# A change to a kernel

A Trainium2 kernel in Tile. Each change is traced through the code before it is run; then its result is given, and at the end why.

## The inputs

From the reference program:

~~~python
D_MODEL = 1024
BATCH = 1
SEQ = 256
DEPTH = 2
ATTN_HEADS = 8
ATTN_KV_HEADS = 2
ATTN_HEAD_DIM = D_MODEL // ATTN_HEADS
ATTN_WIDTH = ATTN_HEADS * ATTN_HEAD_DIM
ATTN_KV_WIDTH = ATTN_KV_HEADS * ATTN_HEAD_DIM
ATTN_ROT_DIM = ATTN_HEAD_DIM // 4
IDX_HEADS = 8
IDX_DIM = 64
IDX_ROT_DIM = IDX_DIM // 4
INDEX_TOPK = 256
Q_BLOCK = 128
ROPE_THETA = 500000.0
GDN_HEADS = 8
GDN_DK = 128
GDN_DV = 128
GDN_QK_WIDTH = GDN_HEADS * GDN_DK
GDN_WIDTH = GDN_HEADS * GDN_DV
GDN_QKV_WIDTH = 2 * GDN_QK_WIDTH + GDN_WIDTH
CONV_K = 4
CHUNK = 64
N_BRANCH = 2
NORM_EPS = 1e-6
IN_SPLITS = [
    ATTN_WIDTH,
    ATTN_KV_WIDTH,
    ATTN_KV_WIDTH,
    ATTN_WIDTH,
    IDX_HEADS * IDX_DIM,
    IDX_DIM,
    IDX_HEADS,
    GDN_QKV_WIDTH,
    GDN_WIDTH,
    GDN_HEADS,
    GDN_HEADS,
    N_BRANCH * D_MODEL,
]
IN_COLS = sum(IN_SPLITS)
IN_SPLIT_IDX = [sum(IN_SPLITS[:i + 1]) for i in range(len(IN_SPLITS) - 1)]
MEM_LEN = 256
MAX_GROUPS = 8
N_BRANCHES = 4
MLA_HEADS = 4
def setup_inputs(seed=0):
    out = dict(first_inputs(seed))
    for name, value in second_inputs(seed + 1).items():
        if name != "x":
            out[name + "_2"] = value
    return out
def setup_inputs(seed=0):
    import zlib
    import numpy as np
    out = dict(_drawn_inputs(seed))
    spreads = {}
    factors = {'norm_gain': 2.796,
     'gdn_norm_gain': 5.653,
     'idx_k_gain': 6.153,
     'final_gain': 2.843,
     'mem_2': 6.915,
     'mla_q_norm_2': 8.0,
     'mla_w_qb_2': 4.566,
     'mla_kv_norm_2': 8.0,
     'mla_w_kvb_2': 3.063,
     'fox_forget_bias_2': 4.296,
     'w_mem_kv_2': 6.401}
    for name, (base, spread) in spreads.items():
        noise = np.random.default_rng([zlib.crc32(name.encode()), seed]).standard_normal(out[name].shape)
        drawn = base * np.exp(spread * noise) if base else spread * noise
        out[name] = __import__('jax').numpy.asarray(drawn.astype(out[name].dtype))
    for name, factor in factors.items():
        out[name] = (out[name] * factor).astype(out[name].dtype)
    return out
~~~

## The kernel

This version passes the check below. Parts that the changes do not touch are left out, as marked.

~~~python
import math
from contextlib import ExitStack
import numpy as np
import concourse.bass as bass
import concourse.tile as tile
from concourse import mybir
from concourse.masks import make_identity
F32 = mybir.dt.float32
F32R = mybir.dt.float32r
I32 = mybir.dt.int32
AF = mybir.ActivationFunctionType
OP = mybir.AluOpType
AX = mybir.AxisListType
PSUM = bass.MemoryType.PSUM
P = 128
D = 1024
NEG = -1.0e30
FILL = -3.0e38
TAKEN = -3.3e38
EPS = 1e-6
LN_EPS = 1e-5
ALPHA = 4.0 ** 0.25
AHEAD = 100
EARLY = 3
ORDER_DSA = """qi*2 q0*2 q1*2 kv*2 s0*4 s1*4 a00*4 a01*4 a10*4 a11*4"""
ORDER_LP = "c*17 lp*5"
ORDER_INV = "inv*6 v*9"
ORDER_GDN = "gdn*9 z*9"
ORDER = """mla mq mq mla sqk sqk mem0 sqk mem1 sqk mla mem0 mem0 mla0 fqk mem1 mem1 mla1 stick fqk mla0 mla0 fqk
 mla1 mla1 fqk fqk bias fv stick fox0 gz fox1 stick gz fox0 fox0 fox1 fox1"""
def _freqs():
    return [(base ** (-np.arange(0, rot, 2) / rot)).astype(np.float32)
            for base, rot in ((500000.0, 32), (500000.0, 16), (10000.0, 32))]
def _plan():
    ar = np.arange
    pad = lambda n: np.full(n, -1)
    plan = {}
    def group(name, l, key, cols, kt=8, sub=None):
        n = len(cols)
        per = max(1, 1024 // n) if sub is None else sub
        pieces = [(k, min(per, kt - k), cols) for k in range(0, kt, per)]
        chunks, cur, size = [], [], 0
        for p in pieces:
            w = p[1] * n
            if size + w > 2048:
                chunks.append(cur)
                cur, size = [], 0
            cur.append(p)
            size += w
        chunks.append(cur)
        plan[key] = [(name, l, c) for c in chunks]
    def cols_b(name, l, key, cols, kt=8):
        tiles = [(0, kt, cols[i:i + P]) for i in range(0, len(cols), P)]
        plan[key] = [(name, l, tiles[i:i + 2]) for i in range(0, len(tiles), 2)]
# ... lines 55 to 71 left out
    c_q, c_kv, k_r, sq, sk, sv, fq, fk, fv, ff, mq, gz, mr = [ar(o[i], o[i + 1]) for i in range(13)]
    h4 = ar(4)[:, None] * 128
    for l in range(2):
        group("w_in_2", l, ("cq", l), np.concatenate([c_q, k_r, ff]))
        group("w_in_2", l, ("ckv", l), np.concatenate([c_kv, sv]))
        group("mla_w_qb_2", l, ("qb", l), ar(384), kt=3)
        group("mla_w_kvb_2", l, ("kvb", l),
              np.concatenate([(h4 + ar(64)).ravel(), (h4 + 64 + ar(64)).ravel()]), kt=2)
        cols_b("w_in_2", l, ("mq", l), mq)
        cols_b("w_in_2", l, ("sqk", l), np.concatenate([sq, sk]))
        cols_b("w_in_2", l, ("fqk", l), np.concatenate([fq, fk, mr]))
        group("w_in_2", l, ("fv", l), fv)
        for j in range(2):
            group("w_in_2", l, ("gz", j, l), gz[512 * j:512 * j + 512])
        group("w_out_2", l, ("wo2", l), ar(1024))
        for n in range(4):
            plan["mu", n, l] = [("w_merge_up_2", l, [(0, 1, ar(1024 * n, 1024 * n + 1024))])]
            plan["wb", n, l] = [(("w_branch_2", n), l, [(0, 2, ar(512)), (0, 2, ar(512, 1024))])]
        cols_b("w_mem_kv_2", l, ("mk", l), ar(256))
        group("w_mem_kv_2", l, ("mv", l), ar(256, 512))
    return plan
def _place(plan):
    at, where = 0, {}
    for key, chunks in plan.items():
        where[key] = []
        for _, _, pieces in chunks:
            f = sum(nk * len(c) for _, nk, c in pieces)
            where[key].append((at, f))
            at += P * f
    return where, at
_PLAN = _plan()
_WHERE, _TOTAL = _place(_PLAN)
def drive(steps, order, keep=()):
    for w in order.split():
        n, _, r = w.partition("*")
        for _ in range(int(r or 1)):
            next(steps[n], None)
    for n, g in steps.items():
        assert n in keep or next(g, None) is None, n
class Kernel:
    def __init__(self, tc, ctx, a, out, stop=4, dump=None):
# ... lines 113 to 115 left out
        pool = lambda name, bufs, **kw: ctx.enter_context(tc.tile_pool(name=name, bufs=bufs, **kw))
# ... lines 117 to 123 left out
        self.dram = pool("dram", 1, space=bass.MemoryType.DRAM)
        self.pm = pool("pm", 4, space=PSUM)
        self.ps = pool("ps", 4, space=PSUM)
    def dbg(self, name, ap):
        if name in self.dump:
            self.nc.sync.dma_start(self.dump[name], ap)
    def fetch(self, key, pools=None):
        nc = self.nc
        got = []
        rawp, hip = pools or (self.raw, self.hl)
        w = self.a["wall"]
        with self.tc.high_priority(offset=self.ahead):
            for (name, l, pieces), (at, f) in zip(_PLAN[key], _WHERE[key]):
                p0 = 0
                for k, nk, cols in pieces:
                    n = nk * len(cols)
                    raw = rawp.tile([P, 1024], F32, name="raw")[:, :n]
                    nc.sync.dma_start(raw, bass.AP(tensor=w.tensor, offset=w.offset + at + P * p0, ap=[[n, P], [1, n]]))
                    hi = hip.tile([P, 1024], F32R, name="hi")[:, :n]
                    lo = hip.tile([P, 1024], F32R, name="lo")[:, :n]
                    nc.scalar.activation(hi, raw, AF.Copy)
                    nc.vector.tensor_tensor(lo, raw, hi.bitcast(F32), op=OP.subtract)
                    v = lambda t: t.rearrange("p (k c) -> p k c", k=nk)
                    got.append((k, nk, len(cols), v(hi), v(lo)))
                    p0 += n
        return got
    def mm3(self, ps, ah, al, wh, wl, first, last):
        m = self.nc.tensor.matmul
        m(ps, ah, wh, start=first, stop=False)
        m(ps, ah, wl, start=False, stop=False)
        m(ps, al, wh, start=False, stop=last)
    def proj_a(self, key, aT, kt=8):
        got = self.fetch(key)
        n = got[0][2]
        ps = [self.pm.tile([P, 512], F32, name="pm")[:, :n] for _ in range(2)]
        for g in got:
            for t in range(2):
                self.piece(ps[t], aT, t, g, kt)
        return ps
    def piece(self, ps, aT, t, g, kt):
        k, nk, _, wh, wl = g
        s = slice(t * P, t * P + P)
        for i in range(nk):
            self.mm3(ps, aT[0][:, k + i, s], aT[1][:, k + i, s], wh[:, i], wl[:, i], k + i == 0, k + i == kt - 1)
    def proj_t(self, keys, aT, kt=8, pools=None):
        got = [self.fetch(k, pools) for k in keys]
        out = [[], []]
        for t in range(2):
            for g in got:
                ps = self.pm.tile([P, 512], F32, name="pm")[:, :g[0][2]]
                for x in g:
                    self.piece(ps, aT, t, x, kt)
                out[t].append(ps)
        return [list(p) for p in zip(*out)]
    def proj_o(self, key, aT):
        got = self.fetch(key)
        ps = [[self.pm.tile([P, 512], F32, name="pm") for _ in range(2)] for _ in range(2)]
        c = [slice(0, 512), slice(512, 1024)]
        def go(gs, t, j):
            for k, _, _, wh, wl in gs:
                s = slice(t * P, t * P + P)
                self.mm3(ps[t][j], aT[0][:, k, s], aT[1][:, k, s], wh[:, 0, c[j]], wl[:, 0, c[j]], k == 0, k == 7)
# ... lines 186 to 193 left out
    def proj_b(self, key, aT):
        ah, al = aT
        for k, nk, _, wh, wl in self.fetch(key):
            ps = self.pm.tile([P, 512], F32, name="pm")[:, :256]
            for i in range(nk):
                self.mm3(ps, wh[:, i], wl[:, i], ah[:, i], al[:, i], i == 0, i == nk - 1)
            yield ps
    def rsqrt(self, dst, src, n):
        v = self.nc.vector
        y = self.tiny.tile([P, 32], F32, name="rs_y")[:, :n]
        if n == 1:
            h = self.tiny.tile([P, 1], F32, name="rs_h")
            q = self.tiny.tile([P, 1], F32, name="rs_q")
# ... lines 207 to 212 left out
        w = self.tiny.tile([P, 32], F32, name="rs_w")[:, :n]
# ... lines 214 to 218 left out
    def small(self, n, name):
        return self.tiny.tile([P, n], F32, name=name)
# ... lines 221 to 238 left out
    def transposes(self, srcs, out_p=P):
        ps = self.ps.tile([P, 4, P], F32, name="ps")
        for i, s in enumerate(srcs):
            self.nc.tensor.transpose(ps[:out_p, i], s, self.ident)
        return ps
    def split(self, ps, hi, lo):
        self.nc.scalar.activation(hi, ps, AF.Copy)
        self.nc.vector.tensor_tensor(lo, ps, hi.bitcast(F32), op=OP.subtract)
    def to_act(self, src, t, aT, kt=8):
        for k in range(0, kt, 4):
            n = min(4, kt - k)
            ps = self.transposes([src[:, (k + i) * P:(k + i + 1) * P] for i in range(n)])
            s = (slice(None), slice(k, k + n), slice(t * P, t * P + P))
            self.split(ps[:, :n], aT[0][s], aT[1][s])
    def act_tiles(self, pool, kt=8, tag="h"):
        return (pool.tile([P, kt, 256], F32R, name=tag + "_hi"), pool.tile([P, kt, 256], F32R, name=tag + "_lo"))
    def wide(self, src, n):
        return bass.AP(tensor=src.tensor, offset=src.offset, ap=[[0, P], [1, n]])
    def start(self):
        nc = self.nc
        self.x = self.xp.tile([P, 2, D], F32, name="x")
        for t in range(2):
            nc.sync.dma_start(self.x[:, t], self.a["x"][t])
        self.ident = self.c.tile([P, P], F32, name="ident")
        make_identity(nc, self.ident)
    def setup(self):
# ... lines 265 to 267 left out
        def load(name, shape, src, pool=c1):
            t = pool.tile(shape, F32, name=name)
            nc.gpsimd.dma_start(t, src)
            return t
        wide = self.wide
        ones = self.ones = c.tile([P, P], F32, name="ones")
        v.memset(ones, 1.0)
        self.up = c.tile([P, P], F32, name="up")
        g.affine_select(out=self.up, in_=ones, pattern=[[1, P]], compare_op=OP.is_ge, fill=0.0, base=0,
                        channel_multiplier=-1)
        self.ntri = c.tile([P, P], F32, name="ntri")
        v.tensor_scalar(self.ntri, ones, -1.0, None, op0=OP.mult)
        self.nones = c.tile([P, P], F32, name="nones")
# ... lines 281 to 283 left out
        self.m8 = c.tile([P, 256], F32, name="m8")
        v.tensor_scalar(self.m8[:, :P], self.up, -8.0, None, op0=OP.mult)
        v.memset(self.m8[:, P:], -8.0)
        self.cm = c.tile([P, 256], F32, name="cm")
# ... lines 288 to 290 left out
        self.Y0 = c1.tile([P, 16, 32], F32, name="Y0")
# ... lines 292 to 297 left out
        pos = c1.tile([P, 2, 2], I32, name="pos")
        nc.gpsimd.dma_start(pos, a["pos"])
        fr = load("freq", [P, 40], wide(a["freq"], 40))
        posf = c1.tile([P, 2, 2], F32, name="posf")
        v.tensor_copy(posf, pos)
        ang = c1.tile([P, 2, 2, 40], F32, name="ang")
# ... lines 304 to 306 left out
        TWO_PI = 2 * math.pi
        n = c1.tile([P, 2, 40], F32, name="ang_n")
# ... lines 309 to 327 left out
        sc = c1.tile([P, 2, 2, 40], F32, name="sincos")
        nc.scalar.activation(sc, ang, AF.Sin)
        self.ropes = []
        for lo, n in ((0, 16), (16, 8), (24, 16)):
            cr = c if lo == 24 else c1
            cc = cr.tile([P, 2, 2 * n], F32, name=f"cos{lo}")
            ss = cr.tile([P, 2, 2 * n], F32, name=f"sin{lo}")
# ... lines 335 to 351 left out
    def gains(self, pool, src, n, tag="gain"):
        t = pool.tile([P, n], F32, name=tag)
        self.nc.sync.dma_start(t, self.wide(src, n))
        return t
    def rope(self, x, table, heads, pool):
        cc, ss, n = table
        v = self.nc.vector
        tmp = pool.tile([P, 2, heads, 2 * n], F32, name="rope_t")
        b = lambda t: t.unsqueeze(2).to_broadcast([P, 2, heads, t.shape[-1]])
        v.tensor_tensor(tmp[..., :n], x[..., n:], b(ss[:, :, :n]), op=OP.mult)
        v.tensor_tensor(tmp[..., n:], x[..., :n], b(ss[:, :, n:]), op=OP.mult)
        v.tensor_tensor(x, x, b(cc), op=OP.mult)
        v.tensor_tensor(x, x, tmp, op=OP.add)
    def rms_rows(self, x, n, t_sum):
        m = t_sum.shape[-1]
        r = self.small(32, "rms_r")[:, :m]
        self.nc.vector.tensor_scalar(r, t_sum, 1.0 / n, EPS, op0=OP.mult, op1=OP.add)
        self.rsqrt(r, r, m)
        return r
    def norm_x(self, pool, gain, inplace=False):
        nc = self.nc
        gain = self.gains(pool, gain, D)
        for t in range(2):
            s2 = self.small(2, "nx_s2")
            ss = self.small(1, "nx_ss")
            h = pool.tile([P, D], F32, name=f"hrow{t}")
# ... lines 378 to 386 left out
    def scoped(self, name, bufs=1, side="left"):
        return self.tc.tile_pool(name=name, bufs=bufs, side=side, reuse_waits="tile")
    def layer1(self, l):
        v, hT = self.nc.vector, self.aT
# ... lines 391 to 395 left out
        with self.scoped("lay") as lay, self.scoped("mix", 2) as mx, ExitStack() as left:
            self.ya = lay.tile([P, 2, D], F32, name="ya")
            self.wb = lay.tile([P, 2, D], F32, name="wb")
            self.kq1 = lay.tile([P, 8, 2, P], F32, name="kq1")
            self.front(l, hT, lay)
            with self.scoped("cv", 2, "right") as cv:
                with self.scoped("kq", 1, "right") as kqp:
                    self.kq0 = kqp.tile([P, 8, 2, P], F32, name="kq0")
# ... lines 404 to 424 left out
    def front(self, l, hT, lay):
        nc, v = self.nc, self.nc.vector
        ps, self.ps_qi = self.proj_t([("x0", l), ("qi", l)], hT)
        x0 = lay.tile([P, 2, 152], F32, name="x0")
# ... lines 429 to 431 left out
        junk = lay.tile([P, 64], F32, name="ki_j")
# ... lines 433 to 440 left out
        self.kiT = lay.tile([P, 256], F32, name="kiT")
        pt = self.transposes([x0[:, t, :128] for t in range(2)])
        nc.scalar.activation(self.kiT, pt[:, :2].rearrange("p a b -> p (a b)"), AF.Copy)
        self.wi = lay.tile([P, 2, 8], F32, name="wi")
        v.tensor_scalar(self.wi, x0[:, :, 128:136], 8.0 ** -0.5 * 64.0 ** -0.5, None, op0=OP.mult)
        self.beta = be = lay.tile([P, 2, 8], F32, name="beta")
# ... lines 447 to 452 left out
        self.g = lay.tile([P, 2, 8], F32, name="g")
        v.tensor_tensor(self.g, sp.rearrange("p (t h) -> p t h", t=2),
                        self.nea[:, l].unsqueeze(1).to_broadcast([P, 2, 8]), op=OP.mult)
        pg = self.ps.tile([P, 4, P], F32, name="ps")
# ... lines 457 to 459 left out
        gcT = lay.tile([16, P], F32, name="gcT")
        nc.scalar.activation(gcT, pg[:16, 1], AF.Copy)
        self.gcd = self.dram.tile([16, P], F32, name="gcd")
        nc.gpsimd.dma_start(self.gcd, gcT)
        self.gc = lay.tile([P, 2, 8], F32, name="gc")
        gcv = self.gc.rearrange("p t h -> p (t h)")
        v.tensor_copy(gcv, pg[:, 0, :16])
        self.ngc = lay.tile([P, 2, 8], F32, name="ngc")
        v.tensor_scalar(self.ngc, self.gc, -1.0, None, op0=OP.mult)
        self.egc = lay.tile([P, 2, 8], F32, name="egc")
        nc.scalar.activation(self.egc, self.gc, AF.Exp)
    def dsa_steps(self, l, hT, dp, dr):
        nc, v = self.nc, self.nc.vector
        qT = dp.tile([P, 8, 256], F32, name="qT")
        kT = dp.tile([P, 2, 256], F32, name="kT")
        va = dp.tile([P, 2, 256], F32, name="va")
        qiT = dp.tile([P, 4, 256], F32, name="qiT")
        masks = [dp.tile([P, P * (t + 1)], F32, name=f"madd{t}") for t in range(2)]
        def turn(src, dst, nb):
            for b in range(0, nb, 2):
                pt = self.transposes([src[:, t, (b + i) * P:(b + i + 1) * P] for i in range(2) for t in range(2)])
                nc.scalar.activation(dst[:, b:b + 2].rearrange("p b t -> p (b t)"),
                                     pt.rearrange("p a b -> p (a b)"), AF.Copy)
        def proj(key):
            ps = self.ps_qi if key == "qi" else self.proj_a((key, l), hT)
            rows = dr.tile([P, 2, 512], F32, name="rows")
# ... lines 486 to 500 left out
        def index(t):
            nk = P * (t + 1)
            sc = dr.tile([P, 256], F32, name="sc")[:, :nk]
            per = 4 // (t + 1)
            for h0 in range(0, 8, 2 * per):
                pts = [self.ps.tile([P, 4, P], F32, name="ps").rearrange("p a b -> p (a b)") for _ in range(2)]
# ... lines 507 to 511 left out
                for o in range(2):
                    rl = dr.tile([P, 512], F32, name="relu")
# ... lines 514 to 535 left out
        def att(t, kv):
            def out(po, rden):
                y = self.ya[:, t, kv * 512:kv * 512 + 512].rearrange("p (h d) -> p h d", h=4)
                for h in range(4):
                    nc.scalar.activation(y[:, h], po[:, h], AF.Copy, scale=rden[:, h:h + 1])
            yield from self.attend(t, [qT[:, kv * 4 + i] for i in range(4)], [kT[:, kv]] * 4, [masks[t]] * 4,
                                   P ** -0.5, [va[:, :, kv * P:kv * P + P]] * 4, P, dr, out)
        steps = {k: proj(k) for k in ("qi", "q0", "q1", "kv")}
# ... lines 544 to 548 left out
    def logits(self, groups, q, k, nk):
        tiles = [self.ps.tile([P, 4, P], F32, name="ps").rearrange("p a b -> p (a b)") for _ in groups]
        for i in range(len(groups[0])):
            for g, hs in enumerate(groups):
                self.nc.tensor.matmul(tiles[g][:, i * nk:i * nk + nk], q(hs[i]), k(hs[i]), start=True, stop=True)
        return [(hs, [t[:, i * nk:i * nk + nk] for i in range(len(hs))]) for hs, t in zip(groups, tiles)]
    def attend(self, t, q, k, add, scale, val, dv, rp, out):
        nc, v = self.nc, self.nc.vector
        nk = P * (t + 1)
        p = rp.tile([P, 4, 256], F32, name="p")
# ... lines 559 to 570 left out
    def weigh(self, nt, p, val, dv, den, rp, out):
        nc, v = self.nc, self.nc.vector
        rden = self.small(4, "at_r")
        v.reciprocal(rden, den)
        pT = rp.tile([P, 2, 4, P], F32, name="pT")
        for kt in range(nt):
            pt = self.transposes([p[:, h, kt * P:kt * P + P] for h in range(4)])
            if kt:
                v.tensor_copy(pT[:, kt], pt)
            else:
                nc.scalar.activation(pT[:, kt], pt, AF.Copy)
        yield
        po = self.ps.tile([P, 4, P], F32, name="ps")
        for h in range(4):
            for kt in range(nt):
                nc.tensor.matmul(po[:, h, :dv], pT[:, kt, h], val[h][:, kt], start=kt == 0, stop=kt == nt - 1)
        out(po[:, :, :dv], rden)
        yield
    def gdn_kq(self, l, hT, cv, lay):
        nc, v = self.nc, self.nc.vector
        self.kqs = lay.tile([P, 2, 8, 2], F32, name="kqs")
        for i, ps in enumerate(self.conv_silu(l, hT, cv, range(16))):
# ... lines 593 to 598 left out
            if h % 2:
                pt = self.transposes(pair)
                sq = cv.tile([P, P], F32, name="sq")
# ... lines 602 to 605 left out
        kk = lay.tile([P, 2, 8, 2], F32, name="kk")
# ... lines 607 to 611 left out
        self.bkv = lay.tile([P, 2, 8], F32, name="bkv")
        self.bk2 = lay.tile([P, 2, 8], F32, name="bk2")
        self.nbke = lay.tile([P, 2, 8], F32, name="nbke")
# ... lines 615 to 617 left out
    def conv_silu(self, l, hT, cv, which):
# ... lines 619 to 621 left out
        got = []
        key = ("qkvb", l)
        for (chunk, wh) in list(zip(_PLAN[key], _WHERE[key]))[todo[0] // 2:todo[-1] // 2 + 1]:
            _PLAN["tmp"], _WHERE["tmp"] = [chunk], [wh]
            for ps in self.proj_b("tmp", hT):
# ... lines 627 to 629 left out
                cx = cv.tile([P, 256], F32, name="conv_x", bufs=3)
                with self.tc.high_priority(offset=self.ahead):
                    nc.scalar.activation(cx, ps, AF.Copy)
                    y = cv.tile([P, 256], F32, name="conv")
# ... lines 634 to 637 left out
                def write(dst, y=y):
                    th = cv.tile([P, 256], F32, name="th")
                    nc.scalar.activation(th, y, AF.Tanh, scale=0.5)
                    n = 256 // len(dst)
                    for i, d in enumerate(dst):
                        s = slice(i * n, i * n + n)
                        v.scalar_tensor_tensor(d, th[:, s], 1.0, y[:, s], op0=OP.add, op1=OP.mult)
                yield write
    def gdn_lp(self, l, gp, gr):
        nc, v, g = self.nc, self.nc.vector, self.nc.gpsimd
        self.L = gp.tile([P, 16, P], F32, name="L")
        self.PT = gp.tile([P, 16, P], F32, name="PT")
        self.T = gp.tile([P, 16, P], F32, name="T")
        self.kd0 = gp.tile([P, 8, P], F32, name="kd0")
        g.memset(self.T, 0.0)
        for c, kq in enumerate((self.kq0, self.kq1)):
            for hg in range(2):
                rb = gr.tile([P, 4, P], F32, name="rb")
                src = self.gcd[c * 8 + hg * 4:c * 8 + hg * 4 + 4]
                nc.gpsimd.dma_start(rb, bass.AP(tensor=src.tensor, offset=src.offset, ap=[[0, P], [P, 4], [1, P]]))
                d4 = gr.tile([P, 4, P], F32, name="d4")
# ... lines 659 to 665 left out
                else:
                    er = gr.tile([P, 4, P], F32, name="er")
                    nc.scalar.activation(er, rb, AF.Exp)
                dl = gr.tile([P, 4, P], F32, name="dl")
                dq = gr.tile([P, 4, P], F32, name="dq")
# ... lines 671 to 674 left out
                for i in range(0, 4, 2):
                    pg = self.ps.tile([P, 4, P], F32, name="ps")
# ... lines 677 to 689 left out
    def gdn_inv(self, l, gp):
        nc, v = self.nc, self.nc.vector
        LX = gp.tile([P, 32, 32], F32, name="LX")
        Y = gp.tile([P, 16, 32], F32, name="Y")
        tmp = gp.tile([P, 16, 32], F32, name="Yt")
        Ld = self.dram.tile([4, 16, 32, 32], F32, name="Ld")
        Yd = self.dram.tile([P, 16, 32], F32, name="Yd")
# ... lines 697 to 720 left out
    def gdn_v(self, l, hT, gp, gr):
        nc, v = self.nc, self.nc.vector
        self.R = gp.tile([P, 2, 8, P], F32, name="R")
        vs = None
        for i, write in enumerate(self.conv_silu(l, hT, gr, range(16, 24))):
            if i % 2 == 0:
                vs = gr.tile([P, 2, 256], F32, name="vs")
# ... lines 728 to 733 left out
    def gdn(self, l, gp, gr):
        nc, v = self.nc, self.nc.vector
        S = gp.tile([P, 8, P], F32, name="S")
        self.gdn_out = []
        mm = nc.tensor.matmul
        for c in range(2):
            for hg in range(2):
                h4 = slice(hg * 4, hg * 4 + 4)
                heads = [(i, hg * 4 + i, c * 8 + hg * 4 + i) for i in range(4)]
                pt = self.ps.tile([P, 4, P], F32, name="ps")
                for i, h, ch in heads:
                    mm(pt[:, i], self.L[:, ch], self.T[:, ch], start=True, stop=True)
                mt = gr.tile([P, 4, P], F32, name="mt")
                nc.scalar.activation(mt, pt, AF.Copy)
                if c == 1:
                    pt = self.ps.tile([P, 4, P], F32, name="ps")
# ... lines 750 to 754 left out
                pt = self.ps.tile([P, 4, P], F32, name="ps")
                for i, h, ch in heads:
                    mm(pt[:, i], self.T[:, ch], self.R[:, c, h], start=True, stop=True)
                y = gr.tile([P, 4, P], F32, name="sy")
# ... lines 759 to 761 left out
                for it in range(3):
                    pt = self.ps.tile([P, 4, P], F32, name="ps")
                    for i, h, ch in heads:
                        mm(pt[:, i], mt[:, i], x[:, i], start=True, stop=True)
                    x = gr.tile([P, 4, P], F32, name="sx")
                    v.tensor_tensor(x, y, pt, op=OP.subtract)
                if c == 0:
                    pt = self.ps.tile([P, 4, P], F32, name="ps")
# ... lines 770 to 772 left out
                po = self.ps.tile([P, 4, P], F32, name="ps")
# ... lines 774 to 779 left out
                junk = gr.tile([P, P], F32, name="o_j")
# ... lines 781 to 794 left out
    def mix(self, l, hT, mx):
        nc, v = self.nc, self.nc.vector
        gg = self.gg[:, l].unsqueeze(1).to_broadcast([P, 4, P])
        for zk, gk in (("zb", "g1"), ("za", "g0")):
            for j in range(2):
                us = []
                for t, ps in enumerate(self.proj_a((zk, j, l), hT)):
                    th = mx.tile([P, 512], F32, name="mth")
                    u = mx.tile([P, 512], F32, name="mu")
# ... lines 804 to 807 left out
                for t, ps in enumerate(self.proj_a((gk, j, l), hT)):
                    th = mx.tile([P, 512], F32, name="mth")
# ... lines 810 to 823 left out
    def memory(self, l):
        nc = self.nc
        with self.scoped("memp", 1, "right") as mp:
            mT = (mp.tile([P, 8, 256], F32R, name="mem_hi"), mp.tile([P, 8, 256], F32R, name="mem_lo"))
            for t in range(2):
                m = mp.tile([P, D], F32, name=f"mem{t}")
# ... lines 830 to 832 left out
            self.mk = self.memo.tile([P, 2, 256], F32, name="mk")
            self.mv = self.memo.tile([P, 2, 256], F32, name="mv")
# ... lines 835 to 838 left out
    def layer2(self, l, last):
        nc, v, tc = self.nc, self.nc.vector, self.tc
        hT = self.aT
# ... lines 842 to 845 left out
        with self.scoped("mgd") as mgd, ExitStack() as inner:
            self.merged = mgd.tile([P, 2, D], F32, name="merged")
            self.lay = lay = inner.enter_context(self.scoped("lay2"))
            us = [lay.tile([P, 512], F32, name=f"zu{i}") for i in range(4)]
            yb = [lay.tile([P, 2, 256], F32, name=f"y{n}") for n in (2, 1, 0, 3)]
            yb = [yb[2], yb[1], yb[0], yb[3]]
            mr = (lay.tile([P, 256], F32R, name="mr_hi"), lay.tile([P, 256], F32R, name="mr_lo"))
            self.rp = rp = inner.enter_context(self.scoped("rp2", 2))
            sbp = inner.enter_context(self.scoped("sbp", 1, "right"))
            with ExitStack() as mla:
                bq = lay.tile([P, 10, 256], F32, name="bq")
                fv = lay.tile([P, 2, 256], F32, name="fv")
                mlp = mla.enter_context(self.scoped("mlp", 1, "right"))
                def turned(key, first):
                    for i, ps in enumerate(self.proj_b((key, l), hT), first):
                        if i < 10:
                            nc.scalar.activation(bq[:, i], ps, AF.Copy)
                        else:
                            self.split(ps, mr[0], mr[1])
                        yield
                def fox_v():
                    for t, ps in enumerate(self.proj_a(("fv", l), hT)):
                        nc.scalar.activation(fv[:, t], ps, AF.Copy)
                    yield
                def gates():
                    mla.close()
                    self.mg = inner.enter_context(self.scoped("mg", 1, "right"))
                    for j in range(2):
                        for t, ps in enumerate(self.proj_a(("gz", j, l), hT)):
                            th = self.mg.tile([P, 512], F32, name="t512")
                            nc.scalar.activation(th, ps, AF.Tanh, scale=0.5)
                            v.scalar_tensor_tensor(us[2 * j + t], th, 1.0, ps, op0=OP.add, op1=OP.mult)
                        yield
# ... lines 879 to 881 left out
                def mla_att(t):
                    yield from self.soft(t, [self.mqT[:, h] for h in range(4)], [self.mkT[:, h] for h in range(4)],
                                         [self.cm[:, P - t * P:]] * 4, 96.0 ** -0.5, vals(self.mvv), yb[0])
                steps = {
# ... lines 886 to 894 left out
                    "mla1": mla_att(1),
                    "stick": self.stick(l, heads(1), heads(2), yb[1], sbp),
                    "bias": self.fox_bias(l, sbp),
                }
                for t in range(2):
                    steps[f"fox{t}"] = self.fox(t, heads(3), heads(4), vals(fv), yb[2])
                drive(steps, ORDER)
                self.merge(l, yb, us, mr, self.mg, rp)
            inner.close()
            with self.scoped("mT2", 1) as mp:
                for t in range(2):
                    self.to_act(self.merged[:, t], t, self.aT)
                ys = self.proj_o(("wo2", l), self.aT)
                lg = self.gains(mp, self.a["ln_gain_2"][l], D)
                lb = self.gains(mp, self.a["ln_bias_2"][l], D, "lnb")
                for t in range(2):
# ... lines 911 to 918 left out
                    h = mp.tile([P, D], F32, name="hrow")
# ... lines 920 to 928 left out
    def mla_in(self, l, pre, rp):
        nc, v, lay = self.nc, self.nc.vector, self.lay
        Sq = AF.Square
        qg = rp.tile([P, 384], F32, name="qg")
        kg = rp.tile([P, 256], F32, name="kg")
        nc.gpsimd.dma_start(qg, self.wide(self.a["mla_q_norm_2"][l], 384))
        nc.gpsimd.dma_start(kg, self.wide(self.a["mla_kv_norm_2"][l], 256))
        cqT = (rp.tile([P, 3, 256], F32R, name="cq_hi"), rp.tile([P, 3, 256], F32R, name="cq_lo"))
        ckT = (rp.tile([P, 2, 256], F32R, name="ck_hi"), rp.tile([P, 2, 256], F32R, name="ck_lo"))
        kr = lay.tile([P, 2, 36], F32, name="kr")
        self.sv = lay.tile([P, 2, 256], F32, name="sv")
        rows = []
        for key, n, gain, cT, pss in (("cq", 384, qg, cqT, pre[0]), ("ckv", 256, kg, ckT, pre[1])):
            for t, ps in enumerate(pss):
                ss = self.small(1, "cq_ss")
                row = rp.tile([P, n], F32, name=f"{key}_row{t}")
# ... lines 945 to 949 left out
                r = self.rms_rows(None, n, ss)
                v.scalar_tensor_tensor(row, ps[:, :n], r, gain, op0=OP.mult, op1=OP.mult)
                rows.append((row, t, cT, n // P))
        yield
        for r in rows:
            self.to_act(*r)
        y = self.small(8, "f_y")
        yv = y.rearrange("p (t h) -> p t h", t=2)
        v.tensor_tensor(yv, kr[:, :, 32:36], self.fb[:, l].unsqueeze(1).to_broadcast([P, 2, 4]), op=OP.add)
        sp = self.softplus(y, 8, -1.0)
        self.lf = lay.tile([P, 2, 4], F32, name="lf")
        v.tensor_scalar(self.lf.rearrange("p t h -> p (t h)"), sp, -1.0, None, op0=OP.mult)
        pe = kr[:, :, :32].unsqueeze(2)
        self.rope(pe, self.ropes[2], 1, rp)
        q = rp.tile([P, 2, 384], F32, name="mq")
        for t, ps in enumerate(self.proj_a(("qb", l), cqT, 3)):
# ... lines 966 to 968 left out
        k = rp.tile([P, 2, 384], F32, name="mk")
        kv = k.rearrange("p t (h d) -> p t h d", h=4)
        self.mvv = lay.tile([P, 2, 256], F32, name="mvv")
        for t, ps in enumerate(self.proj_a(("kvb", l), ckT, 2)):
# ... lines 973 to 977 left out
        self.mqT = lay.tile([96, 4, 256], F32, name="mqT")
        self.mkT = lay.tile([96, 4, 256], F32, name="mkT")
        for src, dst in ((qv, self.mqT), (kv, self.mkT)):
            for h in (0, 2):
                pt = self.transposes([src[:, t, h + i] for i in range(2) for t in range(2)], 96)
                nc.scalar.activation(dst[:, h:h + 2].rearrange("p h t -> p (h t)"),
                                     pt[:96].rearrange("p a b -> p (a b)"), AF.Copy)
    def soft(self, t, q, k, add, scale, val, y):
        def out(po, rden):
            self.nc.vector.tensor_tensor(y[:, t].rearrange("p (h d) -> p h d", h=4), po,
                                         rden.unsqueeze(2).to_broadcast([P, 4, 64]), op=OP.mult)
        return self.attend(t, q, k, add, scale, val, 64, self.rp, out)
    def memory_att(self, t, q, y):
        nc, v, rp = self.nc, self.nc.vector, self.rp
        mk, mv = self.mk, self.mv
        k = [mk[64 * (h % 2):64 * (h % 2) + 64, h // 2] for h in range(4)]
        p = rp.tile([P, 4, 256], F32, name="p")
# ... lines 995 to 1005 left out
        def out(po, rden):
            v.tensor_tensor(y[:, t].rearrange("p (h d) -> p h d", h=4), po,
                            rden.unsqueeze(2).to_broadcast([P, 4, 64]), op=OP.mult)
        yield
        yield from self.weigh(2, p, [mv[:, :, h * 64:h * 64 + 64] for h in range(4)], 64, den, rp, out)
    def fox_bias(self, l, sbp):
        nc, v, lay = self.nc, self.nc.vector, sbp
        mm = nc.tensor.matmul
        lf = self.lf
        pc = self.ps.tile([P, 4, P], F32, name="ps")
        mm(pc[:, 0, :4], self.m8[:, :P], lf[:, 0], start=True, stop=True)
        mm(pc[:, 0, 4:8], self.m8[:, P:], lf[:, 0], start=True, stop=False)
        mm(pc[:, 0, 4:8], self.m8[:, :P], lf[:, 1], start=False, stop=True)
        cq = lay.tile([P, 2, 4], F32, name="cq")
        v.tensor_scalar(cq.rearrange("p t h -> p (t h)"), pc[:, 0, :8], -1.0, None, op0=OP.mult)
        self.fad = ad = [lay.tile([P, 4, 128], F32, name="fad0"), lay.tile([P, 4, 256], F32, name="fad1")]
        for h in range(4):
            pb = self.ps.tile([P, 4, P], F32, name="ps").rearrange("p a b -> p (a b)")
            b = [lf[:, t, h:h + 1].to_broadcast([P, P]) for t in range(2)]
            mm(pb[:, :256], b[0], self.m8, start=True, stop=False)
            mm(pb[:, P:256], b[1], self.m8[:, :P], start=False, stop=True)
            for t in range(2):
                v.scalar_tensor_tensor(ad[t][:, h], pb[:, :P * (t + 1)], cq[:, t, h:h + 1], self.cm[:, P - t * P:],
                                       op0=OP.add, op1=OP.add)
        yield
    def fox(self, t, q, k, val, y):
        yield from self.soft(t, q, k, [self.fad[t][:, h] for h in range(4)], 0.125, val, y)
    def stick(self, l, q, k, y, sbp):
        nc, v, g, lay = self.nc, self.nc.vector, self.nc.gpsimd, sbp
        mm = nc.tensor.matmul
        z = lay.tile([P, 4, 384], F32, name="sbz")
        e = lay.tile([P, 4, 384], F32, name="sbe")
        for h in range(4):
            pz = self.ps.tile([P, 4, P], F32, name="ps").rearrange("p a b -> p (a b)")
# ... lines 1040 to 1044 left out
        nc.scalar.activation(e, e, AF.Ln, bias=1.0)
        v.scalar_tensor_tensor(e, z, 0.0, e, op0=OP.max, op1=OP.add)
        def strict(tile_):
            for s in (slice(0, P), slice(256, 384)):
                g.affine_select(out=tile_[:, :, s], in_=tile_[:, :, s], pattern=[[0, 4], [1, P]],
                                compare_op=OP.is_gt, fill=0.0, base=0, channel_multiplier=-1)
        strict(e)
        yield
        for h in range(4):
            pz = self.ps.tile([P, 4, P], F32, name="ps").rearrange("p a b -> p (a b)")
# ... lines 1055 to 1060 left out
        for t in range(2):
            po = self.ps.tile([P, 4, P], F32, name="ps")
            for h in range(4):
                hs = slice(h * 64, h * 64 + 64)
                mm(po[:, h, :64], z[:, h, t * P:t * P + P], self.sv[:, 0, hs], start=True, stop=t == 0)
                if t:
                    mm(po[:, h, :64], z[:, h, 256:], self.sv[:, 1, hs], start=False, stop=True)
            nc.scalar.activation(y[:, t].rearrange("p (h d) -> p h d", h=4), po[:, :, :64], AF.Copy)
    def merge(self, l, yb, us, mr, mg, rp):
        nc, v = self.nc, self.nc.vector
        mrT = (mr[0].unsqueeze(1), mr[1].unsqueeze(1))
        first = True
        for n in (3, 0, 1, 2):
            tgs = []
            (_, _, _, wh, wl), = self.fetch(("mu", n, l))
            for j in range(2):
                tg = mg.tile([P, 2, 512], F32, name="tg", bufs=3)
                tgs.append(tg)
                for t in range(2):
                    ps = self.pm.tile([P, 512], F32, name="pm")
                    s = slice(t * P, t * P + P)
                    c = slice(j * 512, j * 512 + 512)
                    self.mm3(ps, mr[0][:, s], mr[1][:, s], wh[:, 0, c], wl[:, 0, c], True, True)
                    nc.scalar.activation(tg[:, t], ps, AF.Tanh, scale=0.5)
            y = yb[n]
            for t in range(2):
                u = us[(n // 2) * 2 + t][:, (n % 2) * 256:(n % 2) * 256 + 256]
                v.tensor_tensor(y[:, t], y[:, t], u, op=OP.mult)
            yT = (mg.tile([P, 2, 256], F32R, name="y_hi"), mg.tile([P, 2, 256], F32R, name="y_lo"))
            for t in range(2):
                self.to_act(y[:, t], t, yT, 2)
            got = self.fetch(("wb", n, l))
            for t in range(2):
                for j, (_, _, _, wh, wl) in enumerate(got):
                    ps = self.pm.tile([P, 512], F32, name="pm")
                    s = slice(t * P, t * P + P)
                    for k in range(2):
                        self.mm3(ps, yT[0][:, k, s], yT[1][:, k, s], wh[:, k], wl[:, k], k == 0, k == 1)
                    m = self.merged[:, t, j * 512:j * 512 + 512]
                    if first:
                        v.scalar_tensor_tensor(m, tgs[j][:, t], 1.0, ps, op0=OP.add, op1=OP.mult)
                    else:
                        tmp = mg.tile([P, 512], F32, name="t512")
                        v.scalar_tensor_tensor(tmp, tgs[j][:, t], 1.0, ps, op0=OP.add, op1=OP.mult)
                        v.tensor_tensor(m, m, tmp, op=OP.add)
            first = False
    def run(self):
        nc = self.nc
        self.start()
        with self.scoped("c1") as self.c1:
            for l in range(min(2, self.stop)):
                self.layer1(l)
        if self.stop > 2:
            with self.scoped("nrm", 1) as nrm:
                for t, h in self.norm_x(nrm, self.a["final_gain"], True):
                    pass
            with self.scoped("memo", 1) as memo:
                self.memo = memo
                for l in range(self.stop - 2):
                    self.layer2(l, l == self.stop - 3)
        else:
            for t in range(2):
                nc.sync.dma_start(self.out[t], self.x[:, t])
def body(tc, a, out, **kw):
    with ExitStack() as ctx:
        Kernel(tc, ctx, a, out, **kw).run()
# ... lines 1127 to 1129 left out
    for key, chunks in _PLAN.items():
# ... lines 1131 to 1156 left out
def kernel(**inputs):
    import concourse.bacc as bacc
    from concourse.bass_utils import run_bass_kernel_spmd
    nc = bacc.Bacc("TRN2", target_bir_lowering=False, num_devices=1)
    arrays = {f"in_{k}": v for k, v in pack(inputs).items()}
    args = {k[3:]: nc.dram_tensor(k, v.shape, mybir.dt.from_np(v.dtype), kind="ExternalInput").ap()
            for k, v in arrays.items()}
    out = nc.dram_tensor("out_0", (2, P, D), F32, kind="ExternalOutput").ap()
    with tile.TileContext(nc) as tc:
        body(tc, args, out)
    r = run_bass_kernel_spmd(nc, [arrays], core_ids=[0])
    return r.results[0]["out_0"].reshape(1, 256, D)
~~~

## The check

Each version is built for the chip and then run in the instruction-level simulator with its race detector on. The run must end, and the outputs must be finite and agree with the reference within bounds. A version can fail by a data race, a semaphore race, a deadlock, NaN or inf, wrong values, a read of memory that it has not written, or a refusal by the build. The simulator fills memory that was never written with NaN and refuses most reads of bytes that still belong to an earlier tile. Tile gives a tile its slot at its first write; tiles of one tag take their slots in the order in which the code first writes them, while other ready work may be reordered; a deadlock over slots is found when the kernel is built.

## Change 1, to the kernel above

~~~diff
--- before.py
+++ after.py
@@ -26,8 +26,8 @@
 ORDER_LP = "c*17 lp*5"
 ORDER_INV = "inv*6 v*9"
 ORDER_GDN = "gdn*9 z*9"
-ORDER = """mla mq mq mla sqk sqk mem0 sqk mem1 sqk mla mem0 mem0 mla0 fqk mem1 mem1 mla1 stick fqk mla0 mla0 fqk
- mla1 mla1 fqk fqk bias fv stick fox0 gz fox1 stick gz fox0 fox0 fox1 fox1"""
+ORDER = """mla mq mq mla mq mla bias sqk sqk mem0 sqk mem1 sqk mla mem0 mem0 mla0 gz mem1 mem1 mla1 stick m3
+ gz mla0 mla0 fqk mla1 mla1 fqk bias m3*2 m0 fqk fqk fv stick m0*2 fox0 fox1 stick m1*3 fox0 fox0 fox1 fox1 m2*3"""
 def _freqs():
     return [(base ** (-np.arange(0, rot, 2) / rot)).astype(np.float32)
             for base, rot in ((500000.0, 32), (500000.0, 16), (10000.0, 32))]
@@ -77,9 +77,9 @@
         group("mla_w_qb_2", l, ("qb", l), ar(384), kt=3)
         group("mla_w_kvb_2", l, ("kvb", l),
               np.concatenate([(h4 + ar(64)).ravel(), (h4 + 64 + ar(64)).ravel()]), kt=2)
-        cols_b("w_in_2", l, ("mq", l), mq)
+        cols_b("w_in_2", l, ("mq", l), np.concatenate([mq, mr]))
         cols_b("w_in_2", l, ("sqk", l), np.concatenate([sq, sk]))
-        cols_b("w_in_2", l, ("fqk", l), np.concatenate([fq, fk, mr]))
+        cols_b("w_in_2", l, ("fqk", l), np.concatenate([fq, fk]))
         group("w_in_2", l, ("fv", l), fv)
         for j in range(2):
             group("w_in_2", l, ("gz", j, l), gz[512 * j:512 * j + 512])
@@ -857,11 +857,11 @@
                 fv = lay.tile([P, 2, 256], F32, name="fv")
                 mlp = mla.enter_context(self.scoped("mlp", 1, "right"))
                 def turned(key, first):
-                    for i, ps in enumerate(self.proj_b((key, l), hT), first):
-                        if i < 10:
-                            nc.scalar.activation(bq[:, i], ps, AF.Copy)
+                    for i, ps in enumerate(self.proj_b((key, l), hT)):
+                        if key == "mq" and i == 2:
+                            self.split(ps, mr[0], mr[1])
                         else:
-                            self.split(ps, mr[0], mr[1])
+                            nc.scalar.activation(bq[:, first + i], ps, AF.Copy)
                         yield
                 def fox_v():
                     for t, ps in enumerate(self.proj_a(("fv", l), hT)):
@@ -898,8 +898,10 @@
                 }
                 for t in range(2):
                     steps[f"fox{t}"] = self.fox(t, heads(3), heads(4), vals(fv), yb[2])
+                for n in range(4):
+                    u = [us[(n // 2) * 2 + t][:, (n % 2) * 256:(n % 2) * 256 + 256] for t in range(2)]
+                    steps[f"m{n}"] = self.merge(l, n, yb[n], u, mr, n == 3)
                 drive(steps, ORDER)
-                self.merge(l, yb, us, mr, self.mg, rp)
             inner.close()
             with self.scoped("mT2", 1) as mp:
                 for t in range(2):
@@ -953,6 +955,7 @@
         yield
         for r in rows:
             self.to_act(*r)
+        yield
         y = self.small(8, "f_y")
         yv = y.rearrange("p (t h) -> p t h", t=2)
         v.tensor_tensor(yv, kr[:, :, 32:36], self.fb[:, l].unsqueeze(1).to_broadcast([P, 2, 4]), op=OP.add)
@@ -1009,24 +1012,30 @@
         yield
         yield from self.weigh(2, p, [mv[:, :, h * 64:h * 64 + 64] for h in range(4)], 64, den, rp, out)
     def fox_bias(self, l, sbp):
-        nc, v, lay = self.nc, self.nc.vector, sbp
+        nc, v = self.nc, self.nc.vector
         mm = nc.tensor.matmul
         lf = self.lf
         pc = self.ps.tile([P, 4, P], F32, name="ps")
         mm(pc[:, 0, :4], self.m8[:, :P], lf[:, 0], start=True, stop=True)
         mm(pc[:, 0, 4:8], self.m8[:, P:], lf[:, 0], start=True, stop=False)
         mm(pc[:, 0, 4:8], self.m8[:, :P], lf[:, 1], start=False, stop=True)
-        cq = lay.tile([P, 2, 4], F32, name="cq")
+        cq = sbp.tile([P, 2, 4], F32, name="cq")
         v.tensor_scalar(cq.rearrange("p t h -> p (t h)"), pc[:, 0, :8], -1.0, None, op0=OP.mult)
-        self.fad = ad = [lay.tile([P, 4, 128], F32, name="fad0"), lay.tile([P, 4, 256], F32, name="fad1")]
-        for h in range(4):
-            pb = self.ps.tile([P, 4, P], F32, name="ps").rearrange("p a b -> p (a b)")
-            b = [lf[:, t, h:h + 1].to_broadcast([P, P]) for t in range(2)]
-            mm(pb[:, :256], b[0], self.m8, start=True, stop=False)
-            mm(pb[:, P:256], b[1], self.m8[:, :P], start=False, stop=True)
-            for t in range(2):
-                v.scalar_tensor_tensor(ad[t][:, h], pb[:, :P * (t + 1)], cq[:, t, h:h + 1], self.cm[:, P - t * P:],
-                                       op0=OP.add, op1=OP.add)
+        pr = pc[:4, 2:].rearrange("p a b -> p (a b)")
+        mm(pr, lf[:, 0], self.m8, start=True, stop=False)
+        mm(pr[:, P:], lf[:, 1], self.m8[:, :P], start=False, stop=True)
+        row = sbp.tile([4, 256], F32, name="frow")
+        nc.scalar.activation(row, pr, AF.Copy)
+        rd = self.dram.tile([4, 256], F32, name="frow_d")
+        nc.gpsimd.dma_start(rd, row)
+        rows = sbp.tile([P, 4, 256], F32, name="frows")
+        nc.gpsimd.dma_start(rows, bass.AP(tensor=rd.tensor, offset=rd.offset, ap=[[0, P], [256, 4], [1, 256]]))
+        yield
+        self.fad = [sbp.tile([P, 4, 128], F32, name="fad0"), rows]
+        for t in range(2):
+            for h in range(4):
+                v.scalar_tensor_tensor(self.fad[t][:, h], rows[:, h, :P * (t + 1)], cq[:, t, h:h + 1],
+                                       self.cm[:, P - t * P:], op0=OP.add, op1=OP.add)
         yield
     def fox(self, t, q, k, val, y):
         yield from self.soft(t, q, k, [self.fad[t][:, h] for h in range(4)], 0.125, val, y)
@@ -1066,44 +1075,41 @@
                 if t:
                     mm(po[:, h, :64], z[:, h, 256:], self.sv[:, 1, hs], start=False, stop=True)
             nc.scalar.activation(y[:, t].rearrange("p (h d) -> p h d", h=4), po[:, :, :64], AF.Copy)
-    def merge(self, l, yb, us, mr, mg, rp):
-        nc, v = self.nc, self.nc.vector
-        mrT = (mr[0].unsqueeze(1), mr[1].unsqueeze(1))
-        first = True
-        for n in (3, 0, 1, 2):
-            tgs = []
-            (_, _, _, wh, wl), = self.fetch(("mu", n, l))
-            for j in range(2):
-                tg = mg.tile([P, 2, 512], F32, name="tg", bufs=3)
-                tgs.append(tg)
-                for t in range(2):
-                    ps = self.pm.tile([P, 512], F32, name="pm")
-                    s = slice(t * P, t * P + P)
-                    c = slice(j * 512, j * 512 + 512)
-                    self.mm3(ps, mr[0][:, s], mr[1][:, s], wh[:, 0, c], wl[:, 0, c], True, True)
-                    nc.scalar.activation(tg[:, t], ps, AF.Tanh, scale=0.5)
-            y = yb[n]
+    def merge(self, l, n, y, u, mr, first):
+        nc, v = self.nc, self.nc.vector
+        mg = self.mg
+        yT = (mg.tile([P, 2, 256], F32R, name="y_hi", bufs=2), mg.tile([P, 2, 256], F32R, name="y_lo", bufs=2))
+        for t in range(2):
+            v.tensor_tensor(y[:, t], y[:, t], u[t], op=OP.mult)
+            self.to_act(y[:, t], t, yT, 2)
+        yield
+        tgs = []
+        (_, _, _, wh, wl), = self.fetch(("mu", n, l))
+        for j in range(2):
+            tg = mg.tile([P, 2, 512], F32, name="tg", bufs=3)
+            tgs.append(tg)
             for t in range(2):
-                u = us[(n // 2) * 2 + t][:, (n % 2) * 256:(n % 2) * 256 + 256]
-                v.tensor_tensor(y[:, t], y[:, t], u, op=OP.mult)
-            yT = (mg.tile([P, 2, 256], F32R, name="y_hi"), mg.tile([P, 2, 256], F32R, name="y_lo"))
-            for t in range(2):
-                self.to_act(y[:, t], t, yT, 2)
-            got = self.fetch(("wb", n, l))
-            for t in range(2):
-                for j, (_, _, _, wh, wl) in enumerate(got):
-                    ps = self.pm.tile([P, 512], F32, name="pm")
-                    s = slice(t * P, t * P + P)
-                    for k in range(2):
-                        self.mm3(ps, yT[0][:, k, s], yT[1][:, k, s], wh[:, k], wl[:, k], k == 0, k == 1)
-                    m = self.merged[:, t, j * 512:j * 512 + 512]
-                    if first:
-                        v.scalar_tensor_tensor(m, tgs[j][:, t], 1.0, ps, op0=OP.add, op1=OP.mult)
-                    else:
-                        tmp = mg.tile([P, 512], F32, name="t512")
-                        v.scalar_tensor_tensor(tmp, tgs[j][:, t], 1.0, ps, op0=OP.add, op1=OP.mult)
-                        v.tensor_tensor(m, m, tmp, op=OP.add)
-            first = False
+                ps = self.pm.tile([P, 512], F32, name="pm")
+                s = slice(t * P, t * P + P)
+                c = slice(j * 512, j * 512 + 512)
+                self.mm3(ps, mr[0][:, s], mr[1][:, s], wh[:, 0, c], wl[:, 0, c], True, True)
+                nc.scalar.activation(tg[:, t], ps, AF.Tanh, scale=0.5)
+        yield
+        got = self.fetch(("wb", n, l))
+        for t in range(2):
+            for j, (_, _, _, wh, wl) in enumerate(got):
+                ps = self.pm.tile([P, 512], F32, name="pm")
+                s = slice(t * P, t * P + P)
+                for k in range(2):
+                    self.mm3(ps, yT[0][:, k, s], yT[1][:, k, s], wh[:, k], wl[:, k], k == 0, k == 1)
+                m = self.merged[:, t, j * 512:j * 512 + 512]
+                if first:
+                    v.scalar_tensor_tensor(m, tgs[j][:, t], 1.0, ps, op0=OP.add, op1=OP.mult)
+                else:
+                    tmp = mg.tile([P, 512], F32, name="t512")
+                    v.scalar_tensor_tensor(tmp, tgs[j][:, t], 1.0, ps, op0=OP.add, op1=OP.mult)
+                    v.tensor_tensor(m, m, tmp, op=OP.add)
+        yield
     def run(self):
         nc = self.nc
         self.start()
~~~

### Trace

1. The hunks, in order.
- ORDER: new step sequence; adds m0..m3, a third mq, three bias tokens, moves gz early.
- _plan: the mr columns move from ("fqk", l) to ("mq", l).
- turned: the mr split is at key "mq", i == 2; other tiles go to bq[:, first + i].
- layer2: merge becomes four generators m0..m3 with slices of us, first for n == 3.
- mla_in: one extra yield after the to_act loop, before y, self.lf and rope.
- fox_bias: PSUM view pr of pc, new tiles frow, frow_d (DRAM), frows; fad1 replaced by frows; a yield in the middle.
- merge: y_hi/y_lo with bufs=2, three yields, self.mg read at the first step.

2. The steps dict (lines 886 to 894), mla_in lines 945 to 949, 966 to 968, 973 to 977, parts of attend, memory_att and stick are left out.

3. drive runs generators in Python at trace time, so an attribute must be assigned before another generator reads it. Does self.lf exist at the first bias token? The new prefix is: mla, mq, mq, mla, mq, mla, bias.
- mla #1 runs to the yield after the rows loop.
- mla #2 runs `self.to_act(*r)` and stops at the new yield.
- mla #3 resumes at `y = self.small(8, "f_y")`, reaches `self.lf = lay.tile([P, 2, 4], F32, name="lf")` and writes it with tensor_scalar, with no yield in between.
- bias #1 then reads `lf = self.lf`. It holds this layer's tile.

4. Number of mla steps. The old ORDER has the bare token mla three times; the printed code had one yield, and the drive assert allows more tokens than needed. Old: mla at positions 1, 4, 11. New: positions 1, 4, 6, 14, four tokens for one more yield. The count matches; mla #4 precedes mla0, which reads self.mqT at its first next. Closed.

5. turned. mq has 256 columns (bq has 10 tiles: 2 + 4 + 4), mr 128 (mu has nk = 1). mq+mr gives 3 tiles, chunks of 2 and 1; proj_b yields per piece, i = 0, 1, 2. Three mq tokens; the assert's extra next ends the generator with None. fqk: 4 tiles, tokens fqk, fqk, fqk, fqk, four. sqk four. bq index first + i equals the old enumerate value. mr is written at token 5, far before any mN second step. fox0 comes after the fourth fqk and fv.

6. gates. The first gz runs `mla.close()`, closing mlp, and opens mg. It stands after mla #4 and after mla0 #1. mla_att reads mqT, mkT, mvv from lay and uses self.rp, so mlp is not used again. On the right side the order is sbp, mlp, then mg after mlp closes; frow and frows belong to sbp, which stays open. gz #1 writes us[0], us[1]; gz #2 writes us[2], us[3].

7. Does m3 read us before it is written? For n = 3, u = us[(3 // 2) * 2 + t] = us[2], us[3], columns 256 to 511. In gates `us[2 * j + t]` gets index 2 and 3 at j = 1, the second gz step. The new ORDER around it:
- line 1 ends: mla0 gz mem1 mem1 mla1 stick m3
- line 2 begins: gz mla0 mla0 ...
- gz #1: j = 0, writes us[0], us[1], then `yield` (the yield is inside the j loop, after the t loop).
- m3 #1: `v.tensor_tensor(y[:, t], y[:, t], u[t], op=OP.mult)` with u[0] = us[2][:, 256:512], u[1] = us[3][:, 256:512].
- gz #2 follows only after that, and writes us[2], us[3].
Is there another writer of zu2, zu3? They are fresh tiles `lay.tile([P, 512], F32, name=f"zu{i}")` in lay2, and the only printed writer is the scalar_tensor_tensor in gates. In the old code merge ran after drive, with both gz steps done. Tile tracks dependencies in trace order, so the m3 read has no producer; the gz #2 write on the same vector queue is ordered after it as write-after-read. The read therefore sees bytes that zu2 has never written, on every schedule, in layer2 for l = 0.

8. What the read meets. Tile gives a slot at first write, and here the first access is a read. The bytes are either never written (NaN fill) or still belong to an earlier tile from layer1 pools, which the simulator refuses. After two layer1 passes that used much SBUF, either form is the uninitialised-read class. How the builder treats a read before any write is not shown by the printed lines; the Trainium skill does not say.

9. Other merge orderings. y for n = 3 is the memory output: mem0 and mem1 each have three tokens, all before m3. m0 follows mla0 ×3 and mla1 ×3, reads us[0], us[1], written by gz #1. m1*3 follows the third stick. m2*3 follows fox0 ×3, fox1 ×3. m3 #3 (first = True, overwrite of merged) comes before m0 #3, so adds follow the first write. tg with bufs=3: m3 #2 and #3 are adjacent, m0 #2 and #3 are adjacent, so no more than two are live across a yield. y_hi bufs=2: m3's is released before m1 needs a slot.

10. fox_bias PSUM. pc is one bank. The chain pc[:, 0, 4:8] completes before `mm(pr, lf[:, 0], self.m8, start=True, ...)`; the Trainium skill, PSUM — Partial Sum Buffer, states that the first flag clears bits and not data, so columns 0 to 7 keep their values for cq. pr covers columns 256 to 511 on partitions 0 to 3; the start=False matmul onto columns 384 to 511 finds bits set by the previous one and adds. Shapes: lhsT [128, 4], rhs [128, 256], out [4, 256]. Vector read, TensorE write and scalar read on one bank are serialised by Tile's bank tracking.

11. The DRAM round trip. rd is written, then read through a hand-built AP on rd.tensor; Tile tracks the tile access and inserts the wait. The source broadcast with step 0 is allowed for a source. In bias #2, t = 0 reads rows[:, h, :128] into fad0 for all h before t = 1 overwrites rows in place, elementwise at the same positions. bias #3 does not exist: tokens are two, matching two yields; step 1's count of three is corrected to two. self.fad is set before fox0.

12. Weighing. Steps 3 to 6 and 9 to 11 close. The certain fault is step 7: m3's first step reads zu2 and zu3 before the second gz step writes them. A build refusal (unallocated tile, or SBUF space from frow and bufs=2, a few KiB whose total cannot be formed) would come earlier but is only possible. The forecast is a failure by a read of unwritten or foreign memory at the multiply in merge for n = 3.

Verdict before the run: it reads memory that it has not written, or goes out of bounds (chance of passing: 3 in 100).

### Result

The version read memory that it had not written, or went out of bounds.

~~~text
RuntimeError: Attempt to read data for sbuf tensor zu2_7348 (id: 1155) accessed memory that's potentially conflicting with
  - wb_3644 (line 398, 
~~~

## Trying a fix

Step 7 found it: the message's read of `zu2_7348` is m3's first multiply, and `wb_3644` (line 398) is likely layer1's `self.wb`; the text is cut there. A repair must write us[2], us[3] before m3; reversing j in `gates` keeps ORDER.

~~~diff
--- before.py
+++ after.py
@@ -871,5 +871,5 @@
                     mla.close()
                     self.mg = inner.enter_context(self.scoped("mg", 1, "right"))
-                    for j in range(2):
+                    for j in (1, 0):
                         for t, ps in enumerate(self.proj_a(("gz", j, l), hT)):
                             th = self.mg.tile([P, 512], F32, name="t512")
~~~

The first gz now fills us[2] and us[3], which m3 reads; the second fills us[0] and us[1] before m0 and m1, and m2 comes later still. Tile and step counts stay the same, and each zu tile has its own tag. A second fault, in the new bias round trip or in values, may have been hidden, but those lines trace cleanly, so a pass is likely. Chance of passing: 88 in 100.

The patched version passed the check.

The run confirms the cause: with `for j in (1, 0):` the read is no longer refused, and the rest of change 1 passes with it. No hunk was tested alone, and the patched version was not run on a chip. The patch cures the fault by putting the write before the read in the traced program. It gives up only the early filling of `us[0]` and `us[1]`, which `m0` and `m1` read later. The token order in `ORDER` is another place to mend.

## Why change 1 failed

The rule comes from the code and the message: dependencies follow the order in which `drive` traces the steps, and most reads of an earlier tile's bytes, this one included, are refused. In the original kernel the same multiply was safe because `self.merge(...)` ran after `drive(steps, ORDER)`.

A chip would be harmed too: the vector queue is strict FIFO (the Trainium skill, PSUM — Partial Sum Buffer), so `yb[3]` would be scaled by stale bytes (not run).

The trace in hindsight. Step 7 decided it, by the right cause. Step 1 was false in "three bias tokens": there are two, as step 11 corrected. The first result settles step 8: the build accepted the read before a write, and the bytes belonged to an earlier tile. The patched version settles the space doubt of step 12. Steps 4, 5, 6 and 9 rested on left-out lines: the steps dict, the widths of `mq` and `mr`, and the pool handed to `mla_in`.

To carry over. When a change reorders the steps of a traced program, list for each step the tiles it reads and count the producer's tokens before it, with the loop index each token writes.
